# A change to a kernel

A Trainium2 kernel in Tile for eight cores. Each change is traced through the code before it is run; then its result is given, and at the end why.

## The inputs

From the reference program:

~~~python
D_MODEL = 1024
BATCH = 1
SEQ = 512
DEPTH = 2
N_META = 16
CHUNK = 64
PAD = CHUNK - N_META
CONV_K = 4
RET_HEADS = 4
RET_DK = D_MODEL // 8
RET_DV = D_MODEL // 4
RET_QK = RET_HEADS * RET_DK
RET_VW = RET_HEADS * RET_DV
ROPE_BASE = 10000.0
GDN_HEADS = 4
GDN_DK = D_MODEL // 8
GDN_DV = D_MODEL // 4
GDN_QK = GDN_HEADS * GDN_DK
GDN_VW = GDN_HEADS * GDN_DV
AB_SIZES = (RET_QK, RET_QK, RET_VW, RET_VW, GDN_QK, GDN_QK, GDN_VW, GDN_HEADS, GDN_HEADS, GDN_VW)
AB_IN = 2 * RET_QK + 2 * RET_VW + 2 * GDN_QK + 2 * GDN_VW + 2 * GDN_HEADS
AB_OUT = RET_VW + GDN_VW
SSD_DINNER = 2 * D_MODEL
SSD_HEADDIM = 64
SSD_HEADS = SSD_DINNER // SSD_HEADDIM
SSD_GROUPS = 4
SSD_HPG = SSD_HEADS // SSD_GROUPS
SSD_DSTATE = 128
SSD_GN = SSD_GROUPS * SSD_DSTATE
SSD_CONV_CH = SSD_DINNER + 2 * SSD_GN
SSD_IN = SSD_DINNER + SSD_CONV_CH + SSD_HEADS
D_FF = 4 * D_MODEL
DN_ALPHA = (2 * DEPTH) ** 0.25
DN_BETA = (8 * DEPTH) ** -0.25
N_AB = (DEPTH + 1) // 2
N_C = DEPTH // 2
~~~

The reference program's inputs, by name, type and shape, before any split over the cores:

~~~text
x: bfloat16 [1, 512, 1024]
meta_tokens: bfloat16 [16, 1024]
ab_w_in: bfloat16 [1, 1024, 6152]
ab_ret_gn_w: bfloat16 [1, 1024]
ab_conv_q: bfloat16 [1, 4, 512]
ab_conv_k: bfloat16 [1, 4, 512]
ab_conv_v: bfloat16 [1, 4, 1024]
ab_A_log: bfloat16 [1, 4]
ab_dt_bias: bfloat16 [1, 4]
ab_gdn_norm_w: bfloat16 [1, 256]
ab_w_out: bfloat16 [1, 2048, 1024]
c_w_in: bfloat16 [1, 1024, 5152]
c_conv_w: bfloat16 [1, 4, 3072]
c_conv_b: bfloat16 [1, 3072]
c_A_log: bfloat16 [1, 32]
c_dt_bias: bfloat16 [1, 32]
c_D: bfloat16 [1, 32]
c_norm_w: bfloat16 [1, 2048]
c_w_out: bfloat16 [1, 2048, 1024]
mlp_w1: bfloat16 [2, 1024, 4096]
mlp_w2: bfloat16 [2, 4096, 1024]
ln1_w: bfloat16 [2, 1024]
ln1_b: bfloat16 [2, 1024]
ln2_w: bfloat16 [2, 1024]
ln2_b: bfloat16 [2, 1024]
~~~

## The kernel

This version passes the check below. Parts that the changes do not touch are left out, as marked.

~~~python
import numpy as np
import ml_dtypes
import concourse.bass as bass
from concourse import mybir
BF = mybir.dt.bfloat16
F32 = mybir.dt.float32
ACT = mybir.ActivationFunctionType
OP = mybir.AluOpType
GROUPS = [list(range(8))]
T = 528
P = 128
V = 33
HT = 264
ALPHA = 4.0 ** 0.25
CH = [(0, 128), (128, 128), (256, 128), (384, 128), (512, 16)]
LEVELS = [1, 2, 4, 8, 16, 32, 64]
def input_shard_spec():
    return {}
def _constants():
    i = np.arange(P)
    eye = np.eye(P)
    upper = (i[:, None] <= i[None, :]).astype(np.float64)
# ... lines 23 to 34 left out
    for h in range(4):
        lg = np.log1p(-(2.0 ** (-5.0 - h)))
        dec = np.where(i[:, None] <= i[None, :], np.exp(lg * np.minimum(i[None, :] - i[:, None], 128).clip(0)), 0.0)
        q = np.tile(np.exp(lg * (i + 1))[None], (P, 1))
# ... lines 39 to 42 left out
def kernel(tc, ins, outs):
# ... lines 44 to 51 left out
    with contextlib.ExitStack() as st:
# ... lines 53 to 65 left out
        def S(shape, dt, name):
            return sb.tile(shape, dt, name=name, tag=share.get(name, name))
        def PS(shape, dt=F32):
            return pp.tile(shape, dt, name="ps", tag="ps")
        def PF(shape, dt=F32):
            return pf.tile(shape, dt, name="pf", tag="pf")
        pe = {"on": False, "last": None}
        def chain(i):
            if pe["on"]:
                if pe["last"] is not None:
                    after(i, pe["last"])
                pe["last"] = i
            return i
        def mm(*a, **kw):
            return chain(nc.tensor.matmul(*a, **kw))
        def transpose(*a, **kw):
            return chain(nc.tensor.transpose(*a, **kw))
        SET6 = "natural_log_exp_and_others"
        SILU = "silu_and_others"
        tab = {"load": None, "users": []}
        def after(i, j):
            tc.add_manual_dep(i.ins, j.ins.name, mybir.DependencyInfo(mybir.DependencyClass.NoSync, mybir.DependencyReason.DATA),
                              reason="act table order")
        def behind_arms(i):
            tc.add_manual_dep(i.ins, cmp.cond_inst.name, mybir.DependencyInfo(mybir.DependencyClass.NoSync, mybir.DependencyReason.DATA),
                              reason="behind the arms")
        def table(name, fresh=False):
            i = nc.scalar.preload_act_table_set(name)
            if not fresh:
                for u in tab["users"]:
                    after(i, u)
            tab["load"], tab["users"] = i, []
        def act(*a, **kw):
            i = nc.scalar.activation(*a, **kw)
            if a[2] in (ACT.Exp, ACT.Ln, ACT.Silu):
                if tab["load"] is not None:
                    after(i, tab["load"])
                tab["users"].append(i)
            return i
# ... lines 105 to 107 left out
        def S0(shape, dt, name):
            return l0.tile(shape, dt, name=name)
        fctx = contextlib.ExitStack()
        fp = fctx.enter_context(tc.sbuf_pool(name="front", bufs=1))
        xt = [fp.tile([P, 1024], BF, name=f"xt{i}") for i in range(4)]
        mt = fp.tile([16, 1024], BF, name="mt")
# ... lines 114 to 126 left out
        def ld(dst, src):
            nc.sync.dma_start(out=dst, in_=src.rearrange("(k p) n -> p k n", p=P))
# ... lines 129 to 133 left out
        def bload(c0, n, src, eng):
            eng.dma_start(out=sc[:, c0:c0 + n], in_=src.to_broadcast([P, n]))
# ... lines 136 to 145 left out
        def rload(which, keys, src, each):
            r0 = nrow[which]
            for q, key in enumerate(keys):
                rix[key] = (which, r0 + q * each)
            n = each * len(keys)
            nc.gpsimd.dma_start(out=(rowsA if which == "A" else rowsB)[r0:r0 + n, :], in_=src)
            nrow[which] += n
# ... lines 153 to 178 left out
        def big(name, kt, src, behind=None):
            t = S([P, kt, 1024], BF, name)
            for q in range(0, kt, 4):
                i = nc.sync.dma_start(out=t[:, q:q + 4, :], in_=src.rearrange("(k p) n -> p k n", p=P)[:, q:q + 4, :])
                if behind is not None:
                    tc.add_manual_dep(i.ins, behind.ins.name, mybir.DependencyInfo(mybir.DependencyClass.Sync, mybir.DependencyReason.DATA),
                                      reason="weights behind the exchange")
            return t
# ... lines 187 to 189 left out
        def mlpw(l):
            w1[l] = S([P, 8, 512], BF, f"w1_{l}")
            for q in range(0, 8, 4):
                nc.sync.dma_start(out=w1[l][:, q:q + 4, :],
                                  in_=ins["mlp_w1"][l, :, bass.ds(pid * 512, 512)].rearrange("(k p) n -> p k n", p=P)[:, q:q + 4, :])
            w2[l] = big(f"w2_{l}", 4, ins["mlp_w2"][l, bass.ds(pid * 512, 512), :])
# ... lines 196 to 230 left out
        def colT(dst, rows, n, behind=None, PS=PS):
            p = PS([P, n], BF)
            i = transpose(p[:], rows[:], cb[0:n, 0:n])
            if behind is not None:
                after(i, behind)
            nc.vector.tensor_copy(dst[:], p[:])
        def col(key, j=0, n=1):
            which, r = rix[key]
            return (cA if which == "A" else cB)[:, r + j:r + j + n]
        def diag(key, name, eng, S=S):
            t = S([P, 4, P], BF, name)
            eng.tensor_tensor(t[:], identb.unsqueeze(1).to_broadcast([P, 4, P]), col(key, 0, 4).unsqueeze(2).to_broadcast([P, 4, P]), OP.mult)
            return t
# ... lines 244 to 261 left out
        def proj(wt, c0, evac):
            for j in range(2):
                p = PF([P, 264])
                for k in range(8):
                    mm(p[:], wt[:, k, c0:c0 + 128], hT[:, k, 264 * j:264 * j + 264], start=(k == 0), stop=(k == 7))
                evac(p, j)
        def softplus(sp, x, shape, pool, nm):
            def tl(s):
                return pool.tile(shape, F32, name=nm + s)
            ab, e, l, d = tl("ab"), tl("e"), tl("l"), tl("d")
            nc.vector.scalar_tensor_tensor(ab[:], x, -1.0, x, OP.mult, OP.max)
            act(e[:], ab[:], ACT.Exp, scale=-1.0)
            act(l[:], e[:], ACT.Ln, bias=one[0:shape[0]])
            nc.vector.tensor_scalar(d[:], e[:], 1.0, 1.0 - 1e-6, OP.add, OP.subtract)
            nc.vector.reciprocal(d[:], d[:])
            nc.vector.scalar_tensor_tensor(l[:], l[:], 1e-6, d[:], OP.add, OP.mult)
            nc.vector.tensor_tensor(l[:], l[:], e[:], OP.mult)
            nc.vector.scalar_tensor_tensor(sp, x, 0.0, l[:], OP.max, OP.add)
        def conv_silu(dg, src, dst, bias=None):
            for j in range(2):
                p = PF([P, 264])
                for k in range(4):
                    mm(p[:], dg[:, k, :], src[:, 264 * j + k:264 * j + k + 264], start=(k == 0), stop=(k == 3))
                if bias is None:
                    act(dst[:, 264 * j:264 * j + 264], p[:], ACT.Silu)
                else:
                    act(dst[:, 264 * j:264 * j + 264], p[:], ACT.Silu, bias=bias)
# ... lines 289 to 293 left out
        def proj_pre(n, engines=(0, 1)):
            def ev(p, j):
                dst = pre[n][:, 3 + 264 * j:267 + 264 * j]
                if engines[j]:
                    nc.scalar.copy(dst, p[:])
                else:
                    nc.vector.tensor_copy(dst, p[:])
            proj(w0, 128 * n, ev)
        gS = S0([P, 2, T], BF, "gS0")
        def proj_gate():
            for n in range(2):
                proj(w0, 512 + 128 * n, lambda p, j: act(gS[:, n, 264 * j:264 * j + 264], p[:], ACT.Silu))
        yA = [S([P, 8, 2, V], BF, f"yA0{a}") for a in range(2)]
        with tc.If(pid >= 4) as cmp:
            with tc.sbuf_pool(name="ga", bufs=1) as gp:
                def G_(shape, dt, name):
                    return gp.tile(shape, dt, name=name)
                tab["load"], tab["users"] = None, []
                X = G_([P, 5, P], BF, "X")
                Y = G_([P, 5, P], BF, "Y")
                AT = G_([P, 5, P], BF, "AT")
                att = G_([P, 5, P], BF, "att")
                MT, Pb = {}, {}
                for b in LEVELS[1:]:
                    MT[b] = G_([P, 5, P], BF, f"MT{b}")
                    Pb[b] = G_([P, 5, P], BF, f"Pb{b}")
                    nc.gpsimd.memset(MT[b][:], 0.0)
                    nc.gpsimd.memset(Pb[b][:], 0.0)
                nc.gpsimd.memset(AT[:, 4, :], 0.0)
                qs = G_([P, T], BF, "qs")
                ks = G_([P, T], BF, "ks")
# ... lines 325 to 332 left out
                nc.vector.tensor_copy(scf[:, 0:2], sc[:, 0:2])
                act(nega[:, 0:1], scf[:, 0:1], ACT.Exp)
                nc.vector.tensor_scalar(nega[:, 0:1], nega[:, 0:1], -1.0, None, OP.mult)
                cK = G_([P, 4], F32, "cK")
# ... lines 337 to 339 left out
                dk = G_([P, 4, P], BF, "dk")
                nc.vector.tensor_tensor(dk[:], identb.unsqueeze(1).to_broadcast([P, 4, P]), cK[:].unsqueeze(2).to_broadcast([P, 4, P]), OP.mult)
                sp = G_([P, 5], F32, "sp")
                xa = G_([P, 5], F32, "xa")
# ... lines 344 to 348 left out
                mm(pg[:], upf, g[:], start=True, stop=True)
                gc = G_([P, 5], F32, "gc")
                nc.vector.tensor_copy(gc[:], pg[:])
                beta = G_([P, 5], F32, "beta")
                nc.vector.tensor_scalar(beta[:], ba[:, :, 0], -1.0, 80.0, OP.mult, OP.min)
                act(beta[:], beta[:], ACT.Exp)
                nc.vector.tensor_scalar(beta[:], beta[:], 1.0, None, OP.add)
                nc.vector.reciprocal(beta[:], beta[:])
# ... lines 357 to 368 left out
                rr = {}
                def l2n(src, dst, scale, nm):
                    sq[nm] = G_([P, T], BF, "sq" + nm)
                    rr[nm] = G_([P, T], F32, "rr" + nm)
                    for j in range(2):
                        sl = slice(264 * j, 264 * j + 264)
                        nc.vector.tensor_tensor(sq[nm][:, sl], src[:, sl], src[:, sl], OP.mult)
                        p = PF([P, 264])
                        mm(p[:], ones_1[:], sq[nm][:, sl], start=True, stop=True)
                        act(rr[nm][:, sl], p[:], ACT.Ln, bias=eps6[:])
                        act(rr[nm][:, sl], rr[nm][:, sl], ACT.Exp, scale=-0.5)
                        nc.vector.scalar_tensor_tensor(dst[:, sl], src[:, sl], scale, rr[nm][:, sl], OP.mult, OP.mult)
                l2n(ks, kn, 1.0, "k")
                pR = PS([P, 4, P])
                pB = PS([P, 4, P])
                p16 = PS([P, 2, 16])
                for c, (t0, n) in enumerate(CH):
                    mm((pR[:, c, :] if c < 4 else p16[:, 0, :]), gc[0:n, c:c + 1].to_broadcast([n, P]), cf[0:n, 0:n], start=True, stop=True)
                dts = G_([P, 5, P], F32, "dts")
                for c, (t0, n) in enumerate(CH):
                    nc.vector.tensor_scalar(dts[0:n, c, 0:n], pR[:, c, :] if c < 4 else p16[0:n, 0, :], gc[0:n, c:c + 1], 0.0, OP.subtract, OP.min)
                act(dts[:, 0:4, :], dts[:, 0:4, :], ACT.Exp)
                act(dts[0:16, 4, 0:16], dts[0:16, 4, 0:16], ACT.Exp)
                for c, (t0, n) in enumerate(CH):
                    mm((pB[:, c, :] if c < 4 else p16[:, 1, :]), btb[0:n, c:c + 1].to_broadcast([n, P]), cb[0:n, 0:n], start=True, stop=True)
                dtb = G_([P, 5, P], F32, "dtb")
                nc.vector.tensor_tensor(dtb[:, 0:4, :], dts[:, 0:4, :], pB[:], OP.mult)
# ... lines 396 to 398 left out
                for c, (t0, n) in enumerate(CH):
                    sl = slice(t0, t0 + n)
                    mm((pa[:, c, :] if c < 4 else pa4[:]), kn[:, sl], kn[:, sl], start=True, stop=True)
                nc.vector.tensor_tensor(AT[:, 0:4, :], pa[:], dtb[:, 0:4, :], OP.mult)
                nc.vector.tensor_tensor(AT[0:16, 4, 0:16], pa4[:], dtb[0:16, 4, 0:16], OP.mult)
                def bc(m, n):
                    return m.unsqueeze(1).to_broadcast([P, n, P])
                eR = G_([P, T], BF, "eR")
                act(eR[:, 0:512], pR[:].rearrange("p c t -> p (c t)"), ACT.Exp)
                act(eR[:, 512:T], p16[:, 0, :], ACT.Exp)
                egl = G_([P, 4], F32, "egl")
                nc.vector.tensor_copy(egl[:], pR[:, :, 127])
                ekd = G_([P, 4], F32, "ekd")
                nc.vector.tensor_tensor(ekd[:], egl[:], gc[:, 0:4], OP.subtract)
                act(ekd[:], ekd[:], ACT.Exp)
                act(egl[:], egl[:], ACT.Exp)
                ebg = G_([P, 5], F32, "ebg")
                act(ebg[:], gc[:], ACT.Exp)
                nc.vector.scalar_tensor_tensor(ebg[:], ebg[:], -1.0, beta[:], OP.mult, OP.mult)
                def halves(t, b, nch):
                    v = t[:, 0:nch, :].rearrange("p c (m two r) -> p (c m) two r", two=2, r=b)
                    return v[:, :, 0, :], v[:, :, 1, :]
                def one_chunk(t, b, c, odd):
                    return t[:, c, :].rearrange("p (m two r) -> p m two r", two=2, r=b)[:, :, odd, :]
                nc.vector.tensor_tensor(Y[:], AT[:], bc(mk[1], 5), OP.mult)
                nc.vector.tensor_tensor(Y[:], bc(identb, 5), Y[:], OP.subtract)
                pt = PS([P, 5, P], BF)
                for c in range(5):
                    nc.tensor.transpose(pt[:, c, :], Y[:, c, :], identb)
                nc.scalar.copy(X[:], pt[:])
                for b in LEVELS[1:]:
                    nch = 5 if b < 16 else 4
                    eng = nc.vector if b == 2 else nc.gpsimd
                    m4 = mk[b].rearrange("p (m two r) -> p m two r", two=2, r=b)[:, :, 1, :]
                    for c in range(nch):
                        eng.tensor_tensor(one_chunk(MT[b], b, c, 1), one_chunk(AT, b, c, 1), m4, OP.mult)
                def level(b):
                    nch = 5 if b < 16 else 4
                    pP = PS([P, nch, 64])
                    pX = PS([P, nch, 64])
# ... lines 439 to 449 left out
                    if b < 64:
                        nc.vector.tensor_tensor(xe, xe, pX[:].rearrange("p c (m r) -> p (c m) r", r=b), OP.subtract)
                    nc.vector.tensor_tensor(yo, yo, pY[:].rearrange("p c (m r) -> p (c m) r", r=b), OP.subtract)
                for b in LEVELS[1:]:
                    level(b)
# ... lines 455 to 476 left out
                l2n(qs, qn, P ** -0.5, "q")
                nc.gpsimd.tensor_tensor(dts[:, 0:4, :], dts[:, 0:4, :], bc(upb, 4), OP.mult)
                nc.gpsimd.tensor_tensor(dts[0:16, 4, 0:16], dts[0:16, 4, 0:16], upb[0:16, 0:16], OP.mult)
                pq = PF([P, 4, P])
                pq4 = PF([16, 16])
                for c, (t0, n) in enumerate(CH):
                    sl = slice(t0, t0 + n)
                    mm((pq[:, c, :] if c < 4 else pq4[:]), kn[:, sl], qn[:, sl], start=True, stop=True)
                nc.vector.tensor_tensor(att[:, 0:4, :], pq[:], dts[:, 0:4, :], OP.mult)
                nc.vector.tensor_tensor(att[0:16, 4, 0:16], pq4[:], dts[0:16, 4, 0:16], OP.mult)
                qg = G_([P, T], BF, "qg")
                nc.gpsimd.tensor_tensor(qg[:], qn[:], eR[:], OP.mult)
                nw = G_([P, 5, P], BF, "nw")
                pw = PS([P, 4, P])
# ... lines 491 to 503 left out
                for c, (t0, n) in enumerate(CH):
# ... lines 505 to 509 left out
                    if c < 4:
                        psu = PS([P, 256])
                        mm(psu[:], kd[:, c, :], vn[:, c, :], start=True, stop=True)
                        if c == 0:
                            nc.vector.tensor_copy(Sb[:, c, :], psu[:])
                            nc.vector.tensor_copy(Sf[:], psu[:])
                        else:
                            nc.vector.scalar_tensor_tensor(Sb[:, c, :], Sf[:], egl[:, c:c + 1], psu[:], OP.mult, OP.add)
                            if c < 3:
# ... lines 519 to 531 left out
                for gg in range(4):
# ... lines 533 to 536 left out
                    act(rs[:, sl], pm[:], ACT.Ln, bias=eps6[:])
                    act(rs[:, sl], rs[:, sl], ACT.Exp, scale=-0.5)
                    (nc.gpsimd if gg < 3 else nc.vector).tensor_tensor(o[:, :, sl], o[:, :, sl], gw[:, :, sl], OP.mult)
                    s0 = 4 * (gg % 2)
                    nc.vector.tensor_tensor(yA[gg // 2][:, s0:s0 + 4].rearrange("p s j f -> p j s f"), o[:, :, sl].rearrange("p j (s f) -> p j s f", s=4),
                                            rs[:, sl].rearrange("p (s f) -> p s f", s=4).unsqueeze(1).to_broadcast([P, 2, 4, V]), OP.mult)
        with cmp.Else():
            with tc.sbuf_pool(name="ra", bufs=1) as rp:
                def R_(shape, dt, name):
                    return rp.tile(shape, dt, name=name)
# ... lines 547 to 566 left out
                nc.vector.tensor_tensor(qg[:, 0:512].rearrange("p (c t) -> p c t", c=4), qr[:, 0:512].rearrange("p (c t) -> p c t", c=4),
                                        ret[:, 128:256].unsqueeze(1).to_broadcast([P, 4, P]), OP.mult)
                nc.vector.tensor_tensor(qg[:, 512:T], qr[:, 512:T], ret[:, 128:144], OP.mult)
                vt = R_([P, 5, 256], BF, "vt")
# ... lines 571 to 575 left out
                for c, (t0, n) in enumerate(CH):
# ... lines 577 to 592 left out
                    if c < 4:
                        psu = PS([P, 256])
                        mm(psu[:], kd[:, c, :], vt[:, c, :], start=True, stop=True)
                        if c == 0:
                            nc.vector.tensor_copy(Sf[:], psu[:])
                        else:
                            nc.vector.scalar_tensor_tensor(Sf[:], Sf[:], ret[:, 257:258], psu[:], OP.mult, OP.add)
                        nc.vector.tensor_copy(Sb[:], Sf[:])
# ... lines 601 to 607 left out
                for j in range(2):
                    sl = slice(264 * j, 264 * j + 264)
                    pm = PS([P, 264])
                    for a in range(2):
                        mm(pm[:], ones_256[:], ob[:, a, sl], start=(a == 0), stop=(a == 1))
                    nc.vector.tensor_tensor(o[:, :, sl], o[:, :, sl], pm[:].unsqueeze(1).to_broadcast([P, 2, 264]), OP.subtract)
                    act(ob[:, :, sl], o[:, :, sl], ACT.Square)
                    pv = PS([P, 264])
# ... lines 616 to 618 left out
                    act(rs[:], pv[:], ACT.Ln, bias=eps5[:])
                    act(rs[:], rs[:], ACT.Exp, scale=-0.5)
                    nc.vector.tensor_tensor(o[:, :, sl], o[:, :, sl], rs[:].unsqueeze(1).to_broadcast([P, 2, 264]), OP.mult)
                    nc.vector.tensor_tensor(yA[j][:].rearrange("p s j f -> p j s f"), o[:, :, sl].rearrange("p j (s f) -> p j s f", s=8),
                                            gw[:, :, sl].rearrange("p j (s f) -> p j s f", s=8), OP.mult)
        tab["load"], tab["users"] = None, []
        l0ctx.close()
        psctx.close()
        lanes = [[st.enter_context(tc.psum_pool(name=f"lane{a}{q}", bufs=2)) for q in "sh"] for a in range(2)]
        pe["on"] = True
        def PL(a, shape, dt=F32, held=0):
            return lanes[a][held].tile(shape, dt, name=f"pl{a}{held}", tag=f"pl{a}{held}")
        late = st.enter_context(tc.sbuf_pool(name="late", bufs=1))
        sbr = st.enter_context(tc.sbuf_pool(name="rot", bufs=3))
        def SL(shape, dt, name):
            return late.tile(shape, dt, name=name, tag=share.get(name, name))
        def exchange(dst, src, stream, rearrange=None, repeat=None):
            with tc.collective(replica_groups=GROUPS, shared_outs=[dst], sems=1, stream=stream) as cc:
                (recv,) = cc.sems
                inc = cc.remote_dma_broadcast_einops(dst, src, remote_sem=recv, rearrange=rearrange, repeat=repeat)
                cc.wait_inc(recv, inc, acquire=[dst])
        def alltoall(dst, src, stream):
            exchange(dst, src, stream, rearrange="R p S f -> S p R f")
        def bc8(key):
            return col(key, 0, 8).unsqueeze(2).to_broadcast([P, 8, V])
        class Norm:
            def __init__(self, lane, pz, hprev, wkey, bkey, name, want_f32=True):
                self.wkey, self.bkey, self.want = wkey, bkey, want_f32
                self.zb = SL([P, 8, V], BF, name + "zb")
                self.sq = SL([P, 8, V], BF, name + "sq")
                self.z = SL([P, 8, V], F32, name + "z")
                self.rs = SL([P, V], F32, name + "rs")
                self.hb = SL([P, 8, V], BF, name + "hb")
                self.lane = lane
                nc.vector.scalar_tensor_tensor(self.zb[:], hprev[:], ALPHA, pz[:], OP.mult, OP.add)
                act(self.sq[:], self.zb[:], ACT.Square)
                nc.vector.scalar_tensor_tensor(self.z[:], hprev[:], ALPHA, pz[:], OP.mult, OP.add)
            def st0(self):
                self.pst = PL(self.lane, [P, 2, V])
                for k in range(8):
                    mm(self.pst[:, 0, :], ones_ln[:], self.zb[:, k, :], start=(k == 0), stop=(k == 7))
            def st1(self):
                z, rs, pst, hb = self.z, self.rs, self.pst, self.hb
                for k in range(8):
                    mm(pst[:, 1, :], ones_ln[:], self.sq[:, k, :], start=(k == 0), stop=(k == 7))
                act(rs[:], pst[:, 0, :], ACT.Square)
                nc.vector.tensor_tensor(rs[:], pst[:, 1, :], rs[:], OP.subtract)
                v2 = nc.vector.tensor_scalar(rs[:], rs[:], 0.0, None, OP.max)
                act(rs[:], rs[:], ACT.Ln, bias=eps5[:])
                act(rs[:], rs[:], ACT.Exp, scale=-0.5)
                after(nc.vector.tensor_tensor(z[:], z[:], pst[:, 0:1, :].to_broadcast([P, 8, V]), OP.subtract), v2)
                nc.vector.tensor_tensor(z[:], z[:], bc8(self.wkey), OP.mult)
                nc.vector.tensor_tensor(z[:], z[:], rs[:].unsqueeze(1).to_broadcast([P, 8, V]), OP.mult)
                nc.vector.tensor_tensor(hb[:], z[:], bc8(self.bkey), OP.add)
                if self.want:
                    nc.gpsimd.tensor_tensor(z[:], z[:], bc8(self.bkey), OP.add)
                return z, hb
        class Out:
            def __init__(self, l, a, wt, yr, hprev):
                self.l, self.a, self.wt, self.yr, self.hprev = l, a, wt, yr, hprev
                self.pz = PL(a, [P, 8, V], held=1)
            def op(self, m0, m1):
                for m in range(m0, m1):
                    for k in range(16):
                        i = mm(self.pz[:, m, :], self.wt[:, k, 128 * m:128 * m + 128], self.yr[:, k, :], start=(k == 0), stop=(k == 15))
                if m1 == 8:
                    self.last = i
                    l, a = self.l, self.a
                    if l == 0 and a == 0:
                        layer1_constants(i)
                    self.n = Norm(a, self.pz, self.hprev, f"ln1_w{l}", f"ln1_b{l}", f"l1{l}{a}")
                    self.st0 = self.n.st0
            def st1(self, t):
                z, hb = self.n.st1()
                gather(t, self.a, hb)
                return z
        class Mlp:
            def __init__(self, l, hT, hprev, sink):
                self.l, self.hT, self.hprev, self.sink = l, hT, hprev, sink
                self.hid = [SL([P, 4, HT], BF, f"hid{l}{a}") for a in range(2)]
                self.parts = [SL([P, 8, 8, V], BF, f"part{l}{a}") for a in range(2)]
                self.recs = [SL([P, 8, HT], BF, f"rec{l}{a}") for a in range(2)]
                self.n = [None, None]
            def up(self, a, m0=0, m1=4):
                l = self.l
                for m in range(m0, m1):
                    p = PL(a, [P, HT], held=m % 2)
                    for k in range(8):
                        mm(p[:], w1[l][:, k, 128 * m:128 * m + 128], self.hT[a][:, k, :], start=(k == 0), stop=(k == 7))
                    r = sbr.tile([P, HT], F32, name="relu")
                    act(r[:], p[:], ACT.Relu)
                    e = nc.vector.tensor_tensor(self.hid[a][:, m, :], r[:], r[:], OP.mult)
                    if m == 0 and l == 0 and a == 1:
                        wo1_load(4, 6, e)
            def down(self, a, m0=0, m1=8):
                l = self.l
                for m in range(m0, m1):
                    p = PL(a, [P, HT], held=m % 2)
                    for k in range(4):
                        mm(p[:], w2[l][:, k, 128 * m:128 * m + 128], self.hid[a][:, k, :], start=(k == 0), stop=(k == 3))
                    dst = self.parts[a][:, :, m, :]
                    src = p[:].rearrange("p (s f) -> p s f", f=V)
                    e = (nc.vector.tensor_copy if m % 2 and (a == 0 or m == 7) else nc.scalar.copy)(dst, src)
                    if m == 0 and l == 0 and a == 0:
                        wo1_load(0, 4, e)
                if m1 == 8:
                    alltoall(self.recs[a][:], self.parts[a][:].rearrange("p s m f -> p s (m f)"), a)
            def ident(self, a):
                l = self.l
                q = PL(a, [P, 8, V], held=1)
                for r in range(8):
                    mm(q[:].rearrange("p m f -> p (m f)"), identb, self.recs[a][:, r, :], start=(r == 0), stop=(r == 7))
                self.n[a] = Norm(a, q, self.hprev[a], f"ln2_w{l}", f"ln2_b{l}", f"l2{l}{a}", want_f32=(l == 0))
            def st0(self, a):
                self.n[a].st0()
            def st1(self, a):
                self.sink(a, *self.n[a].st1())
            def first(self):
                self.up(1)
                self.ident(0)
                self.down(1, 0, 2)
                self.st0(0)
                self.down(1, 2, 3)
                self.st1(0)
                self.down(1, 3, 8)
        def gather(t, a, hb):
            exchange(t[a][:].rearrange("p k (r f) -> p k r f", f=V), hb[:], a, repeat="R p k f -> S p k R f")
        def send(l, yA, a):
            yR = SL([P, 8, 2 * V], BF, f"yR{l}{a}")
            alltoall(yR[:], yA[a][:].rearrange("p s j f -> p s (j f)"), a)
            return yR[:].rearrange("p r (j f) -> p (r j) f", j=2)
        L1 = {}
        def layer1_constants(op):
            colT(cB, rowsB, P, op, lambda sh, dt: PL(0, sh, dt))
            after(nc.vector.tensor_copy(scf[:, 2:14], sc[:, 2:14]), op)
            act(nega[:, 1:5], scf[:, 2:6], ACT.Exp)
            nc.vector.tensor_scalar(nega[:, 1:5], nega[:, 1:5], -1.0, None, OP.mult)
            dmx = [diag(f"mx{j}", f"dmx{j}", nc.gpsimd) for j in range(2)]
            dmB = diag("mB", "dmB", nc.gpsimd)
            dmC = diag("mC", "dmC", nc.gpsimd)
            dI = S([P, 4, P], BF, "dI")
            for a in range(4):
                nc.gpsimd.tensor_scalar(dI[:, a, :], identb, scf[:, 10 + a:11 + a], None, OP.mult)
            nb = S([P, 2], F32, "nb")
            for q, key in enumerate(("mBb", "mCb")):
                nc.vector.tensor_scalar(nb[:, q:q + 1], col(key), -1.0, None, OP.mult)
            L1.update(nb=nb, dmx=dmx, dmB=dmB, dmC=dmC, dI=dI)
        def wo1_load(q0, q1, behind):
            if wo[1] is None:
                wo[1] = S([P, 16, 1024], BF, "wo1")
            for q in range(2 * q0, 2 * q1, 2):
                i = nc.sync.dma_start(out=wo[1][:, q:q + 2, :], in_=ins["c_w_out"][0].rearrange("(k p) n -> p k n", p=P)[:, q:q + 2, :])
                tc.add_manual_dep(i.ins, behind.ins.name, mybir.DependencyInfo(mybir.DependencyClass.Sync, mybir.DependencyReason.DATA),
                                  reason="weights behind the exchange")
        sb1 = st.enter_context(tc.sbuf_pool(name="m1", bufs=1))
        sbt = st.enter_context(tc.sbuf_pool(name="m1t", bufs=3))
        C = 88
        def S1(shape, dt, name):
            return sb1.tile(shape, dt, name=name, tag=name)
        hT1 = [SL([P, 8, HT], BF, f"hT1{a}") for a in range(2)]
        yk = [send(0, yA, a) for a in range(2)]
        o = [Out(0, a, wo[0], yk[a], hown[a]) for a in range(2)]
        o[0].op(0, 8)
        o[1].op(0, 1)
        o[0].st0()
        o[1].op(1, 3)
        h1 = [o[0].st1(hT1), None]
        o[1].op(3, 8)
        o[1].st0()
        h1[1] = o[1].st1(hT1)
        hT2 = [SL([P, 8, HT], BF, f"hT2{a}") for a in range(2)]
        h2 = [None, None]
        mpre = [[S1([P, HT + 3], BF, f"mpre{n}{a}") for a in range(2)] for n in range(4)]
        for n in range(4):
            nc.gpsimd.memset(mpre[n][0][:, 0:3], 0.0)
        def sink0(a, z, hb):
            h2[a] = z
            gather(hT2, a, hb)
        def mproj(a, n, eng):
            p = PL(a, [P, HT], held=n % 2)
            for k in range(8):
                mm(p[:], wc[:, k, 256 + 128 * n:384 + 128 * n], hT2[a][:, k, :], start=(k == 0), stop=(k == 7))
            e = (nc.vector.tensor_copy if eng == 0 else nc.scalar.copy)(mpre[n][a][:, 3:HT + 3], p[:])
            if a == 0 and n == 0:
                wo1_load(6, 8, e)
            if a == 0:
                nc.gpsimd.tensor_copy(mpre[n][1][:, 0:3], mpre[n][0][:, HT:HT + 3])
            return e
        dmx, dmB, dmC, dI, nb = (L1[q] for q in ("dmx", "dmB", "dmC", "dI", "nb"))
        Sb = [S1([P, 256], BF, f"mSb{c}") for c in range(5)]
        Sf = S1([P, 4, 64], F32, "mSf")
        yM = [SL([P, 8, 2, V], BF, f"yA1{a}") for a in range(2)]
        def mixer(a):
            def t1(shape, dt, name):
                return S1(shape, dt, f"{name}{a}")
            def PM(shape, dt=F32, held=0):
                return PL(a, shape, dt, held)
            def sig(t):
                act(t, t, ACT.Ln, bias=one[0:t.shape[0]])
                act(t, t, ACT.Exp, scale=-1.0)
            dt = t1([C, 3, 4], F32, "dt")
            g = t1([C, 12], F32, "mg")
            gc = t1([C, 12], F32, "mgc")
            g3 = t1([C, 3, 12], BF, "g3")
            gr = t1([C, 12], F32, "gr")
            gT = t1([36, C], BF, "gT")
            Bf, Cf = t1([P, HT], BF, "Bf"), t1([P, HT], BF, "Cf")
            egl = t1([P, 3, 4], F32, "megl")
            w2d = t1([C, 3, 4], F32, "mw2d")
            eR = [t1([P, 4, C], BF, f"eR{c}") for c in range(3)]
            M = [t1([C, 4, C], BF, f"M{c}") for c in range(3)]
            xt, xdt, xdd = (t1([C, 3, 4, 64], BF, nm) for nm in ("xt", "xdt", "xdd"))
            Bt = t1([C, 3, P], BF, "Bt")
            GT = t1([C, 3, C], BF, "GT")
            zS = t1([P, 2, HT], BF, "zS")
            H = {}
            def d():
                pdt = PM([C, 3, 4])
                for c in range(3):
                    for k in range(8):
                        mm(pdt[:, c, :], hT2[a][:, k, C * c:C * c + C], wc[:, k, 768:772], start=(k == 0), stop=(k == 7))
                dtr = t1([C, 3, 4], F32, "dtr")
                nc.vector.tensor_tensor(dtr[:], pdt[:], scf[0:C, 6:10].unsqueeze(1).to_broadcast([C, 3, 4]), OP.add)
                softplus(dt[:], dtr[:], [C, 3, 4], sb1, f"ms{a}")
                nc.vector.tensor_tensor(g[:].rearrange("p (c h) -> p c h", c=3), dt[:], nega[0:C, 1:5].unsqueeze(1).to_broadcast([C, 3, 4]), OP.mult)
            def gg():
                pg = PM([C, 12])
                mm(pg[:], upf[0:C, 0:C], g[:], start=True, stop=True)
                nc.vector.tensor_copy(gc[:], pg[:])
                nc.vector.tensor_copy(g3[:, 0, :], gc[:])
                nc.vector.tensor_tensor(gr[:], gc[:], g3[:, 0, :], OP.subtract)
                nc.vector.tensor_copy(g3[:, 1, :], gr[:])
                nc.vector.tensor_tensor(g3[:, 2, :], gr[:], g3[:, 1, :], OP.subtract)
            def gt():
                pgT = PM([36, C], BF)
                transpose(pgT[:], g3[:].rearrange("p a b -> p (a b)"), identb[0:C, 0:C])
                nc.vector.tensor_copy(gT[:], pgT[:])
            def conv(q):
                p = PM([P, HT], held=1)
                if q == 0:
                    H["tb"] = sbt.tile([P, 768], F32, name="mtmp")
                tb = H["tb"]
                for k in range(4):
                    mm(p[:], (dmB, dmC)[q][:, k, :], mpre[2 + q][a][:, k:k + HT], start=(k == 0), stop=(k == 3))
                act(tb[:, HT * q:HT * q + HT], p[:], ACT.Exp, scale=-1.0, bias=nb[:, q:q + 1])
                H[q] = p
                if q:
                    sig(tb[:, 0:2 * HT])
                    for q, (dst, key) in enumerate(((Bf, "mBb"), (Cf, "mCb"))):
                        nc.vector.scalar_tensor_tensor(dst[:], H[q][:], col(key), tb[:, HT * q:HT * q + HT], OP.add, OP.mult)
            def decay(c):
                pR = PM([P, 4, C])
                for hh in range(4):
                    r = 4 * c + hh
                    mm(pR[:, hh, :], sel[:, r:r + 1].to_broadcast([36, P]), gT[:], start=True, stop=True)
                E = sbt.tile([C, 4, C], F32, name="mE")
                nc.vector.tensor_tensor(E[:], pR[0:C], gc[:, 4 * c:4 * c + 4].unsqueeze(2).to_broadcast([C, 4, C]), OP.subtract)
                nc.vector.tensor_copy(egl[:, c, :], pR[:, :, C - 1])
                nc.vector.tensor_scalar(E[:], E[:], 0.0, None, OP.min)
                if a or c:
                    act(eR[c][:], pR[:], ACT.Exp)
                act(M[c][:], E[:], ACT.Exp)
                if c == 2:
                    nc.vector.tensor_tensor(w2d[:].rearrange("p c h -> p (c h)"), egl[0:C].rearrange("p c h -> p (c h)"), gc[:], OP.subtract)
                    act(w2d[:], w2d[:], ACT.Exp)
                    act(egl[:], egl[:], ACT.Exp)
            def convx(u):
                if u == 0:
                    H["tx"] = sbt.tile([P, 768], F32, name="mtmp")
                tx = H["tx"]
                n = 2 - u
                px = PM([C, n, 2, P], held=1)
                for c in range(2 * u, 2 * u + n):
                    p = px[:, c % 2]
                    mm(p.rearrange("p a b -> p (a b)"), ones_1[0:1, 0:C], brow[:], start=True, stop=False, skip_group_check=True)
                    for j in range(2):
                        for k in range(4):
                            mm(p[:, j, :], mpre[j][a][:, C * c + k:C * c + k + C], dmx[j][:, k, :], start=False, stop=(k == 3), skip_group_check=True)
                t = tx[0:C, 512 * u:512 * u + 256 * n]
                pv = px[:].rearrange("p c a b -> p (c a b)")
                cs = slice(2 * u, 2 * u + n)
                act(t, pv, ACT.Exp, scale=-1.0)
                sig(t)
                nc.vector.tensor_tensor(xt[:, cs].rearrange("p c a b -> p (c a b)"), pv, t, OP.mult)
                nc.vector.tensor_tensor(xdt[:, cs], xt[:, cs], dt[:, cs].unsqueeze(3).to_broadcast([C, n, 4, 64]), OP.mult)
            def xd():
                for c in range(3 - a):
                    nc.gpsimd.tensor_tensor(xdd[:, c], xdt[:, c], w2d[:, c, :].unsqueeze(2).to_broadcast([C, 4, 64]), OP.mult)
            def bt():
                pBt = PM([C, 3, P], BF)
                for c in range(3):
                    transpose(pBt[:, c, :], Bf[:, C * c:C * c + C], identb)
                nc.vector.tensor_copy(Bt[:], pBt[:])
                pG = PM([C, 3, C])
                for c in range(3):
                    mm(pG[:, c, :], Bf[:, C * c:C * c + C], Cf[:, C * c:C * c + C], start=True, stop=True)
                nc.vector.tensor_tensor(GT[:], pG[:], upb[0:C, 0:C].unsqueeze(1).to_broadcast([C, 3, C]), OP.mult)
                for c in range(3):
                    nc.vector.tensor_tensor(M[c][:], M[c][:], GT[:, c, :].unsqueeze(1).to_broadcast([C, 4, C]), OP.mult)
                    if a or c:
                        (nc.gpsimd if c < 2 else nc.vector).tensor_tensor(eR[c][:], eR[c][:], Cf[:, C * c:C * c + C].unsqueeze(1).to_broadcast([P, 4, C]), OP.mult)
            def zp(n):
                if n == 0:
                    H["tz"] = sbt.tile([P, 768], F32, name="mtmp")
                tz = H["tz"]
                p = PM([P, HT], held=1)
                for k in range(8):
                    mm(p[:], wc[:, k, 128 * n:128 * n + 128], hT2[a][:, k, :], start=(k == 0), stop=(k == 7))
                act(tz[:, HT * n:HT * n + HT], p[:], ACT.Exp, scale=-1.0)
                H[f"z{n}"] = p
                if n:
                    sig(tz[:, 0:2 * HT])
                    for n in range(2):
                        nc.vector.tensor_tensor(zS[:, n, :], H[f"z{n}"][:], tz[:, HT * n:HT * n + HT], OP.mult)
            def state(c):
                if c > 2 - a:
                    return
                cg = 3 * a + c
                pS = PM([P, 4, 64])
                mm(pS[:].rearrange("p a b -> p (a b)"), Bt[:, c, :], xdd[:, c].rearrange("p a b -> p (a b)"), start=True, stop=True)
                if cg == 0:
                    nc.vector.tensor_copy(Sf[:], pS[:])
                else:
                    nc.vector.tensor_tensor(Sf[:], Sf[:], egl[:, c, :].unsqueeze(2).to_broadcast([P, 4, 64]), OP.mult)
                    nc.vector.tensor_tensor(Sf[:], Sf[:], pS[:], OP.add)
                nc.scalar.copy(Sb[cg][:], Sf[:].rearrange("p a b -> p (a b)"))
            def out(j):
                py = PM([P, HT], held=j)
                for c in range(3):
                    cg = 3 * a + c
                    for b in range(2):
                        hh = 2 * j + b
                        dst = py[64 * b:64 * b + 64, C * c:C * c + C]
                        mm(dst, xt[:, c, hh, :], dI[0:C, hh, 0:C], start=True, stop=False, skip_group_check=True)
                        mm(dst, xdt[:, c, hh, :], M[c][:, hh, :], start=False, stop=(cg == 0), skip_group_check=True)
                        if cg:
                            mm(dst, Sb[cg - 1][:, 64 * hh:64 * hh + 64], eR[c][:, hh, :], start=False, stop=True, skip_group_check=True)
                nc.vector.tensor_tensor(yM[a][:, :, j, :], py[:].rearrange("p (s f) -> p s f", s=8), zS[:, j, :].rearrange("p (s f) -> p s f", s=8), OP.mult)
            st = {"d": d, "g": gg, "t": gt, "B": lambda: conv(0), "C": lambda: conv(1), "x": lambda: convx(0), "w": lambda: convx(1),
                  "T": bt, "X": xd, "z": lambda: zp(0), "Z": lambda: zp(1), "y": lambda: out(0), "Y": lambda: out(1)}
            for n, e in ((0, 1), (1, 0), (2, 0), (3, 1)):
                st[f"p{n}"] = lambda n=n, e=e: mproj(a, n, e)
            for c in range(3):
                st[f"r{c}"] = lambda c=c: decay(c)
                st[f"s{c}"] = lambda c=c: state(c)
            return st
        def group_norm(a, yk):
            ysq = sb1.tile([P, 16, V], BF, name="ysq", tag=f"zS{a}")
            yn = sb1.tile([P, 16, V], BF, name="yn", tag=f"xt{a}")
            rsm = S1([P, 4, V], F32, f"rsm{a}")
            pms = PL(a, [P, 4, V])
            act(ysq[:], yk, ACT.Square)
            for gg in range(4):
                for k in range(4):
                    mm(pms[:, gg, :], ones_512[:], ysq[:, 4 * gg + k, :], start=(k == 0), stop=(k == 3))
            act(rsm[:], pms[:], ACT.Ln, bias=eps6[:])
            act(rsm[:], rsm[:], ACT.Exp, scale=-0.5)
            nc.vector.tensor_tensor(yn[:], yk, col("c_norm", 0, 16).unsqueeze(2).to_broadcast([P, 16, V]), OP.mult)
            nc.vector.tensor_tensor(yn[:].rearrange("p (g k) f -> p g k f", g=4), yn[:].rearrange("p (g k) f -> p g k f", g=4),
                                    rsm[:].unsqueeze(2).to_broadcast([P, 4, 4, V]), OP.mult)
            return yn
        mix = [mixer(a) for a in range(2)]
        def run(a, names):
            for nm in names.split():
                mix[a][nm]()
        ml = Mlp(0, hT1, h1, sink0)
        ml.up(0)
        ml.down(0)
        ml.first()
        run(0, "p2 d p3")
        ml.ident(1)
        run(0, "p0")
        ml.st0(1)
        run(0, "p1")
        ml.st1(1)
        run(0, "B C g x t r0 w r1 r2 X z T Z")
        run(1, "d p2")
        run(0, "s0")
        run(1, "p3")
        run(0, "s1")
        run(1, "p0")
        run(0, "s2")
        run(1, "p1")
        run(0, "y Y")
        yk = [send(1, yM, 0), None]
        run(1, "B C g x t r0 w r1 r2 X z")
        yn = group_norm(0, yk[0])
        run(1, "T Z")
        hT3 = [SL([P, 8, HT], BF, f"hT3{a}") for a in range(2)]
        o0 = Out(1, 0, wo[1], yn, h2[0])
        o0.op(0, 2)
        run(1, "s0")
        o0.op(2, 5)
        run(1, "s1")
        o0.op(5, 8)
        run(1, "y Y")
        yk[1] = send(1, yM, 1)
        o0.st0()
        h3 = [o0.st1(hT3), None]
        o1 = Out(1, 1, wo[1], group_norm(1, yk[1]), h2[1])
        o1.op(0, 8)
        out = outs[0]
        oalls = S([V, 2, 8, 1024], BF, "oall")
        def sink1(a, z, hb):
            oall = oalls[:, a]
            orow = SL([V, 1024], BF, f"orow{a}")
            po = PL(a, [P, 8, P], BF)
            for k in range(8):
                transpose(po[0:V, k, :], hb[:, k, :], identb)
            for g in range(2):
                (nc.scalar.copy if g else nc.vector.tensor_copy)(orow[:, 512 * g:512 * g + 512], po[0:V, 4 * g:4 * g + 4].rearrange("p k f -> p (k f)"))
            exchange(oall, orow[:], a, repeat="R p f -> S p R f")
            if a == 0:
                nc.sync.dma_start(out=out[0, 0:17, :], in_=oall[16:V, 0, :])
                nc.sync.dma_start(out=out[0, 17:248, :].rearrange("(r p) f -> p r f", p=V), in_=oall[:, 1:8, :])
            else:
                nc.sync.dma_start(out=out[0, 248:512, :].rearrange("(r p) f -> p r f", p=V), in_=oall)
        ml = Mlp(1, hT3, h3, sink1)
        ml.up(0, 0, 1)
        o1.st0()
        ml.up(0, 1, 2)
        h3[1] = o1.st1(hT3)
        ml.up(0, 2, 4)
        ml.down(0)
        ml.first()
        ml.ident(1)
        ml.st0(1)
        ml.st1(1)
~~~

## The check

Each version is built for the chip and then run in the instruction-level simulator with its race detector on. The run must end, and the outputs must be finite and agree with the reference within bounds. A version can fail by a data race, a semaphore race, a deadlock, NaN or inf, wrong values, a read of memory that it has not written, or a refusal by the build. The simulator fills memory that was never written with NaN and refuses most reads of bytes that still belong to an earlier tile. Tile gives a tile its slot at its first write; tiles of one tag take their slots in the order in which the code first writes them, while other ready work may be reordered; a deadlock over slots is found when the kernel is built.

## Change 1, to the kernel above

~~~diff
--- before.py
+++ after.py
@@ -709,7 +709,7 @@
                     act(r[:], p[:], ACT.Relu)
                     e = nc.vector.tensor_tensor(self.hid[a][:, m, :], r[:], r[:], OP.mult)
                     if m == 0 and l == 0 and a == 1:
-                        wo1_load(4, 6, e)
+                        wo1_load(2, 4, e)
             def down(self, a, m0=0, m1=8):
                 l = self.l
                 for m in range(m0, m1):
@@ -720,7 +720,7 @@
                     src = p[:].rearrange("p (s f) -> p s f", f=V)
                     e = (nc.vector.tensor_copy if m % 2 and (a == 0 or m == 7) else nc.scalar.copy)(dst, src)
                     if m == 0 and l == 0 and a == 0:
-                        wo1_load(0, 4, e)
+                        wo1_load(0, 2, e)
                 if m1 == 8:
                     alltoall(self.recs[a][:], self.parts[a][:].rearrange("p s m f -> p s (m f)"), a)
             def ident(self, a):
@@ -771,7 +771,7 @@
                 tc.add_manual_dep(i.ins, behind.ins.name, mybir.DependencyInfo(mybir.DependencyClass.Sync, mybir.DependencyReason.DATA),
                                   reason="weights behind the exchange")
         sb1 = st.enter_context(tc.sbuf_pool(name="m1", bufs=1))
-        sbt = st.enter_context(tc.sbuf_pool(name="m1t", bufs=3))
+        sbt = st.enter_context(tc.sbuf_pool(name="m1t", bufs=4))
         C = 88
         def S1(shape, dt, name):
             return sb1.tile(shape, dt, name=name, tag=name)
@@ -799,8 +799,8 @@
             for k in range(8):
                 mm(p[:], wc[:, k, 256 + 128 * n:384 + 128 * n], hT2[a][:, k, :], start=(k == 0), stop=(k == 7))
             e = (nc.vector.tensor_copy if eng == 0 else nc.scalar.copy)(mpre[n][a][:, 3:HT + 3], p[:])
-            if a == 0 and n == 0:
-                wo1_load(6, 8, e)
+            if a == 1 and n == 2:
+                wo1_load(4, 8, e)
             if a == 0:
                 nc.gpsimd.tensor_copy(mpre[n][1][:, 0:3], mpre[n][0][:, HT:HT + 3])
             return e
@@ -856,7 +856,7 @@
             def conv(q):
                 p = PM([P, HT], held=1)
                 if q == 0:
-                    H["tb"] = sbt.tile([P, 768], F32, name="mtmp")
+                    H["tb"] = sbt.tile([P, 2 * HT], F32, name="mtmp")
                 tb = H["tb"]
                 for k in range(4):
                     mm(p[:], (dmB, dmC)[q][:, k, :], mpre[2 + q][a][:, k:k + HT], start=(k == 0), stop=(k == 3))
@@ -871,22 +871,20 @@
                 for hh in range(4):
                     r = 4 * c + hh
                     mm(pR[:, hh, :], sel[:, r:r + 1].to_broadcast([36, P]), gT[:], start=True, stop=True)
-                E = sbt.tile([C, 4, C], F32, name="mE")
-                nc.vector.tensor_tensor(E[:], pR[0:C], gc[:, 4 * c:4 * c + 4].unsqueeze(2).to_broadcast([C, 4, C]), OP.subtract)
+                E = sbt.tile([P, 2 * HT], F32, name="mtmp")[0:C, 0:4 * C].rearrange("p (h t) -> p h t", h=4)
+                nc.vector.tensor_tensor(E, pR[0:C], gc[:, 4 * c:4 * c + 4].unsqueeze(2).to_broadcast([C, 4, C]), OP.subtract)
                 nc.vector.tensor_copy(egl[:, c, :], pR[:, :, C - 1])
-                nc.vector.tensor_scalar(E[:], E[:], 0.0, None, OP.min)
+                nc.vector.tensor_scalar(E, E, 0.0, None, OP.min)
                 if a or c:
                     act(eR[c][:], pR[:], ACT.Exp)
-                act(M[c][:], E[:], ACT.Exp)
+                act(M[c][:], E, ACT.Exp)
                 if c == 2:
                     nc.vector.tensor_tensor(w2d[:].rearrange("p c h -> p (c h)"), egl[0:C].rearrange("p c h -> p (c h)"), gc[:], OP.subtract)
                     act(w2d[:], w2d[:], ACT.Exp)
                     act(egl[:], egl[:], ACT.Exp)
             def convx(u):
-                if u == 0:
-                    H["tx"] = sbt.tile([P, 768], F32, name="mtmp")
-                tx = H["tx"]
                 n = 2 - u
+                tx = sbt.tile([P, 2 * HT], F32, name="mtmp") if u == 0 else sbt.tile([P, HT], F32, name="mz")
                 px = PM([C, n, 2, P], held=1)
                 for c in range(2 * u, 2 * u + n):
                     p = px[:, c % 2]
@@ -894,7 +892,7 @@
                     for j in range(2):
                         for k in range(4):
                             mm(p[:, j, :], mpre[j][a][:, C * c + k:C * c + k + C], dmx[j][:, k, :], start=False, stop=(k == 3), skip_group_check=True)
-                t = tx[0:C, 512 * u:512 * u + 256 * n]
+                t = tx[0:C, 0:256 * n]
                 pv = px[:].rearrange("p c a b -> p (c a b)")
                 cs = slice(2 * u, 2 * u + n)
                 act(t, pv, ACT.Exp, scale=-1.0)
@@ -904,6 +902,10 @@
             def xd():
                 for c in range(3 - a):
                     nc.gpsimd.tensor_tensor(xdd[:, c], xdt[:, c], w2d[:, c, :].unsqueeze(2).to_broadcast([C, 4, 64]), OP.mult)
+                for c in range(3):
+                    nc.vector.tensor_tensor(M[c][:], M[c][:], GT[:, c, :].unsqueeze(1).to_broadcast([C, 4, C]), OP.mult)
+                    if a or c:
+                        (nc.gpsimd if c < 2 else nc.vector).tensor_tensor(eR[c][:], eR[c][:], Cf[:, C * c:C * c + C].unsqueeze(1).to_broadcast([P, 4, C]), OP.mult)
             def bt():
                 pBt = PM([C, 3, P], BF)
                 for c in range(3):
@@ -913,23 +915,14 @@
                 for c in range(3):
                     mm(pG[:, c, :], Bf[:, C * c:C * c + C], Cf[:, C * c:C * c + C], start=True, stop=True)
                 nc.vector.tensor_tensor(GT[:], pG[:], upb[0:C, 0:C].unsqueeze(1).to_broadcast([C, 3, C]), OP.mult)
-                for c in range(3):
-                    nc.vector.tensor_tensor(M[c][:], M[c][:], GT[:, c, :].unsqueeze(1).to_broadcast([C, 4, C]), OP.mult)
-                    if a or c:
-                        (nc.gpsimd if c < 2 else nc.vector).tensor_tensor(eR[c][:], eR[c][:], Cf[:, C * c:C * c + C].unsqueeze(1).to_broadcast([P, 4, C]), OP.mult)
             def zp(n):
-                if n == 0:
-                    H["tz"] = sbt.tile([P, 768], F32, name="mtmp")
-                tz = H["tz"]
+                tz = sbt.tile([P, HT], F32, name="mz")
                 p = PM([P, HT], held=1)
                 for k in range(8):
                     mm(p[:], wc[:, k, 128 * n:128 * n + 128], hT2[a][:, k, :], start=(k == 0), stop=(k == 7))
-                act(tz[:, HT * n:HT * n + HT], p[:], ACT.Exp, scale=-1.0)
-                H[f"z{n}"] = p
-                if n:
-                    sig(tz[:, 0:2 * HT])
-                    for n in range(2):
-                        nc.vector.tensor_tensor(zS[:, n, :], H[f"z{n}"][:], tz[:, HT * n:HT * n + HT], OP.mult)
+                act(tz[:], p[:], ACT.Exp, scale=-1.0)
+                sig(tz[:])
+                nc.vector.tensor_tensor(zS[:, n, :], p[:], tz[:], OP.mult)
             def state(c):
                 if c > 2 - a:
                     return
@@ -985,34 +978,30 @@
         ml.up(0)
         ml.down(0)
         ml.first()
-        run(0, "p2 d p3")
+        run(0, "p2 p3 d")
         ml.ident(1)
+        run(0, "B C")
+        ml.st0(1)
         run(0, "p0")
-        ml.st0(1)
-        run(0, "p1")
         ml.st1(1)
-        run(0, "B C g x t r0 w r1 r2 X z T Z")
-        run(1, "d p2")
-        run(0, "s0")
-        run(1, "p3")
-        run(0, "s1")
-        run(1, "p0")
-        run(0, "s2")
-        run(1, "p1")
+        run(0, "g p1 x w t T r0 r1 r2 X")
+        run(1, "p2 p3 d")
+        run(0, "s0 z s1 Z s2")
+        run(1, "B C p0")
         run(0, "y Y")
         yk = [send(1, yM, 0), None]
-        run(1, "B C g x t r0 w r1 r2 X z")
+        run(1, "g p1 t x w T r0 r1 r2 X")
         yn = group_norm(0, yk[0])
-        run(1, "T Z")
+        run(1, "z Z")
         hT3 = [SL([P, 8, HT], BF, f"hT3{a}") for a in range(2)]
         o0 = Out(1, 0, wo[1], yn, h2[0])
+        run(1, "s0")
         o0.op(0, 2)
-        run(1, "s0")
-        o0.op(2, 5)
         run(1, "s1")
-        o0.op(5, 8)
+        o0.op(2, 4)
         run(1, "y Y")
         yk[1] = send(1, yM, 1)
+        o0.op(4, 8)
         o0.st0()
         h3 = [o0.st1(hT3), None]
         o1 = Out(1, 1, wo[1], group_norm(1, yk[1]), h2[1])
~~~

### Trace

1. The hunks in order.
 - `wo1_load(4, 6, e)` in `up` becomes `(2, 4, e)`; `(0, 4, e)` in `down` becomes `(0, 2, e)`.
 - Pool `m1t` goes from 3 to 4 buffers.
 - `mproj`: the load `(6, 8)` at a=0, n=0 becomes `(4, 8)` at a=1, n=2.
 - `conv`: `mtmp` shrinks from 768 to 528 fp32 columns.
 - `decay`: tag `mE` goes; E is a view of an `mtmp` tile.
 - `convx`: its scratch is local, `mtmp` for u=0 and new tag `mz` for u=1; `t` starts at column 0.
 - `xd` takes over from `bt` the products of M with GT and of eR with Cf.
 - `zp`: one `mz` tile per n, finished at once; the pairing through `H` goes.
 - Driver: stages of both mixers and the pieces of `o0.op` are reordered.

2. Does `wo1` still get all 16 rows before it is read? The loop is `range(2 * q0, 2 * q1, 2)`, writing `q:q + 2`. (0,2) writes rows 0..3, (2,4) rows 4..7, (4,8) rows 8..15, so 16 in total, none twice. The first call is in `ml.down(0)`, where `wo[1] is None` makes the tile, so its creation and first write stay where they were. The last call comes from "p2" of `run(1, "p2 p3 d")`; `Out(1, 0, wo[1], ...)` is built later and its matmuls read `self.wt[:, k, ...]` after the writes in code order, so Tile orders them. The new gate `e` is the vector copy of `mproj(1, 2)`; it depends on `hT2[1]`, gathered in `ml.st1(1)` earlier. No cycle: nothing before that copy reads `wo1`. The printed loads later on the sync queue are the output stores, which need the result anyway. The entry of `share` for `wo1` is in left-out lines, but the tile's first write has not moved.

3. Space in `m1t`. Before: `mtmp` 768·4 = 3072 B × 3 = 9216, `mE` 4·88·4 = 1408 × 3 = 4224, together 13440 B per partition. After: `mtmp` 528·4 = 2112 × 4 = 8448, `mz` 264·4 = 1056 × 4 = 4224, together 12672 B. The pool shrinks by 768 B, and no other allocation grows.

4. Bounds of the views. `conv` writes columns 0..263 and 264..527 of 528 and `sig` reads all 528, only when q=1, after both are written. E needs 4·88 = 352 of 528 columns on partitions 0..87; the rearranged view has shape [88, 4, 88], equal to `pR[0:C]` and to M[c]. `convx` u=0 uses 256·2 = 512 of 528; u=1 uses 256 of 264. In each case `act(t, pv, ACT.Exp...)` writes exactly what `sig(t)` reads, and `one[0:t.shape[0]]` takes 88 rows. `zp` writes all of `tz` before `sig(tz[:])`. No unwritten column is read.

5. Does a view E whose tile object has no name lose its slot early? The release depends on all accessors, which are recorded on the tile by the access. `send` likewise returns only a view of `yR`. The last accessor of E is the `act(M[c][:], E, ACT.Exp)`.

6. Slots of `mtmp`, first writes in code order: tb0, tx0, E0, E1, E2 of mixer 0, then tb, tx, E0, E1, E2 of mixer 1. E2 of mixer 0 takes the slot of tb0, whose last readers are the two products at the end of `conv(1)`, issued before. The second tb takes that of tx0, last read in `convx(0)`. For `mz`: w, z, Z, then w of mixer 1, z, Z; the fifth waits for the first, done inside `convx(1)`. Every release precedes its reuse in code order and waits on nothing later, so there is no cycle.

7. PSUM slots, with the PE chained in code order by `chain`. Each lane has two buffers per tag, eight banks in total. Lane 0 held=1 goes p3, B, C, p1, x, w, z, Z, Y. B and C fill both buffers. p1 needs B's bank, freed by `scalar_tensor_tensor(dst[:], H[q][:], ...)` at the end of `conv(1)`; that needs only the two convolutions and ACT work, no later matmul. x then needs C's bank, freed in the same loop. `zp` now reads `p` inside its own call, so a bank is held for less time. Lane 0 held=0: p2, d, p0, g, t, pBt, pG, r0, r1, r2, then the states; each reader uses values from earlier calls. Lane 1: `ident(1)` and `st0(1)` interleave with lane 0 work, and mixer 1 starts only after `ml.st1(1)`. A bank never waits on a later PE instruction.

8. Dependencies inside mixer 0: "p2 p3 d", "B C", "p0", "g p1 x w t T r0 r1 r2 X".
 - B and C read `mpre[2]`, `mpre[3]`: written by p2 and p3.
 - x and w read `mpre[0]`, `mpre[1]` and `dt`: p0, p1 and d all precede.
 - r0 reads `gT` (t) and `gc` (g).
 - T reads Bf, Cf, written by C.
 - X reads `xdt` (x, w), `w2d` (r2), M and eR (r0..r2), GT (T).
 X therefore comes after both producers of each moved product, which is what moving them out of `bt` requires, since T now runs before r0.

9. Could `y` read M or eR before the moved products? `out` reads `M[c]` and `eR[c]` after X in both strings: "s0 z s1 Z s2" follows X for mixer 0, "z Z", s0, s1 follow X for mixer 1. The GPSIMD products for c<2 have eR and Cf as operands, both SBUF; the Trainium skill's PSUM page bars GpSimd only from PSUM. The vector products M·GT are in SBUF too. For a=0, c=0, eR is neither written nor multiplied, and `if cg:` skips its read. Each product is applied once.

10. Mixer 1: the halo `mpre[n][1][:, 0:3]` is written by the gpsimd copy in `mproj(0, n)`; all four run before `run(1, "B C p0")`. x needs p0 and p1: "B C p0" then "g p1 t x". `state(0)` and `state(1)` of mixer 1 give cg 3 and 4; `out` reads `Sb[2]`, `Sb[3]`, `Sb[4]`, and `Sb[2]` comes from s2 of mixer 0, earlier. `zS` is complete before each "y".

11. Reused tags: `group_norm(0)` takes `zS0` and `xt0`, last read in "y Y" of mixer 0, which come first. `pms` is in lane 0 held=0. `o0.op(0,2)`, `(2,4)`, `(4,8)` cover m=0..7 once; between them only lane 1 runs, and `pz` keeps its lane 0 bank until its last reader. Each m is one complete group of 16 matmuls, so a later start, which clears bits but not data as the Trainium skill's PSUM page states, cannot spoil a finished column.

12. Exchanges: per stream the order stays. Stream 0: gather of `hT2[0]`, send of yM[0], gather of `hT3[0]`. Stream 1: gather of `hT2[1]`, send of yM[1]. `yk[1] = send` still precedes `o0.st1`, and no wait or increment was altered.

13. Operand rules: `zS` is one PSUM input `p` times SBUF `tz`; E is PSUM `pR` minus SBUF `gc`; `pv` times `t` likewise. Each has a single PSUM tensor input, as the skill's PSUM page demands, and all SBUF operands start at partition 0.

14. Weighing: no printed line gives a fault. The riskiest new access is the product of M and eR moved to `xd`, closed by X standing after both T and r2 in each driver string; next is E sharing `mtmp`, closed by step 6. The leftover risk is the unseen `share` table and the scheduler's handling of the new order. The forecast is that the version passes.

Verdict before the run: it passes the check (chance of passing: 90 in 100).

### Result

The version passed the check.

## Why change 1 passed

A near version read memory that it had not written, or went out of bounds:

~~~text
concourse.bass_interp.WorkerFailure: Worker process crashed during simulation: 1 (exit code 1), 2 (exit code 1), 3 (exit code 1), 4 (exit code 1), 5 (exit code 1), 6 (exit code 1), 7 (exit code 1), 8 (exit code 1)
Worker 1 raised RuntimeError: Attempt to read data for sbuf tensor eR10_1698 (id: 171) accessed memory that's uninitialized
(The other workers' errors are in this exception's `raised`, and on stderr.)
~~~

From that version to this one:

~~~diff
--- before.py
+++ after.py
@@ -903,4 +903,8 @@
                 for c in range(3 - a):
                     nc.gpsimd.tensor_tensor(xdd[:, c], xdt[:, c], w2d[:, c, :].unsqueeze(2).to_broadcast([C, 4, 64]), OP.mult)
+                for c in range(3):
+                    nc.vector.tensor_tensor(M[c][:], M[c][:], GT[:, c, :].unsqueeze(1).to_broadcast([C, 4, C]), OP.mult)
+                    if a or c:
+                        (nc.gpsimd if c < 2 else nc.vector).tensor_tensor(eR[c][:], eR[c][:], Cf[:, C * c:C * c + C].unsqueeze(1).to_broadcast([P, 4, C]), OP.mult)
             def bt():
                 pBt = PM([C, 3, P], BF)
@@ -912,8 +916,4 @@
                     mm(pG[:, c, :], Bf[:, C * c:C * c + C], Cf[:, C * c:C * c + C], start=True, stop=True)
                 nc.vector.tensor_tensor(GT[:], pG[:], upb[0:C, 0:C].unsqueeze(1).to_broadcast([C, 3, C]), OP.mult)
-                for c in range(3):
-                    nc.vector.tensor_tensor(M[c][:], M[c][:], GT[:, c, :].unsqueeze(1).to_broadcast([C, 4, C]), OP.mult)
-                    if a or c:
-                        (nc.gpsimd if c < 2 else nc.vector).tensor_tensor(eR[c][:], eR[c][:], Cf[:, C * c:C * c + C].unsqueeze(1).to_broadcast([P, 4, C]), OP.mult)
             def zp(n):
                 tz = sbt.tile([P, HT], F32, name="mz")
~~~

The weak place is the string `"g p1 x w t T r0 r1 r2 X"`. It runs T, which is `bt`, before the three `decay` calls that write `M[c]` and `eR[c]`. In the earlier kernel `"r0 w r1 r2 X z T Z"` put T after r2, so the products could stand in `bt`. Here they stand in `xd`, run as X. X follows r2, and it also follows T, which writes `GT`; `Cf` was written earlier still, by C. Every operand of the products is then written first, and `out` reads them later still.

The near version differs only in keeping that loop in `bt`. With T ahead of r0, the loop read tiles that nothing had written. The message names `eR10`, which is `eR1` with `a` = 0: chunk 1 of mixer 0. The reader is likely the GpSimd product `eR[c]` times `Cf`, since chunk 0 is skipped for `a` = 0. `M[0]` was also unwritten there, but its product waits for `GT`, which likely let the `eR` read come first.

The rule comes from the message and the stated check: a product's read of unwritten memory stops the run. Tile orders a read after writes that precede it in the code, so a read placed before its producer gets no wait.

On a chip. No chip run of this version is shown, and a pass in the simulator leaves that open.

The trace in hindsight. The forecast was right. Step 8 decided it: X "comes after both producers of each moved product", with T noted as running before r0; step 9 added that `out` reads only after X. The near version's failure shows that this was the real risk. The recount agrees: 13440 B before and 12672 B after in `m1t`, 16 rows of `wo1` loaded once each, E2 of mixer 0 in the slot of the first `mtmp`, the fifth `mz` waiting for the first, and 512 of 528 columns in `convx(0)`. Step 2 left the `share` entry for `wo1` open, and step 14 kept that table and the scheduler as residual doubt. The pass settles both for this build in the simulator.

To carry over. When a driver string reorders stages, list the tiles each stage updates in place and check that their first writers still come earlier in the code; a product moved ahead of its producer is a read of unwritten memory.
